# A change to a kernel

A Trainium2 kernel in raw Bass. Each change is traced through the code before it is run; then its result is given, and at the end why.

## The inputs

From the reference program:

~~~python
D_MODEL = 1024
BATCH = 1
SEQ = 512
DEPTH = 2
PLE_DIM = 256
ROPE_THETA = 500000.0
MAX_POS_OFFSET = 4096
A_HEAD_DIM = 64
A_HEADS = D_MODEL // (2 * A_HEAD_DIM)
A_ROT = A_HEAD_DIM // 4
A_PATTERNS = ((128, 1), (512, 4), (2048, 16))
B_HEADS = D_MODEL // 128
B_Q_LORA = 3 * D_MODEL // 8
B_KV_LORA = D_MODEL // 4
B_NOPE = 64
B_ROPE = 32
B_V = 64
C_HEAD_DIM = 64
C_HEADS = D_MODEL // (2 * C_HEAD_DIM)
C_ROT = C_HEAD_DIM // 4
D_FF = 256 * math.ceil(8 * D_MODEL / 3 / 256)
CONV_WIDTH = 3
Q_BLOCK = 128
LN_EPS = 1e-5
RMS_EPS = 1e-6
NEG_INF = -1e30
N_AB = (DEPTH + 1) // 2
N_C = DEPTH // 2
ALPHA = (2 * DEPTH) ** 0.25
BETA = (8 * DEPTH) ** -0.25
A_WIDTH = A_HEADS * A_HEAD_DIM
AB_IN = 3 * A_WIDTH + B_Q_LORA + B_KV_LORA + B_ROPE
AB_MIX = A_WIDTH + B_HEADS * B_V
C_QK = C_HEADS * 2 * C_HEAD_DIM
C_MIX = C_HEADS * 2 * C_HEAD_DIM
N_BRANCH = 4
BRANCH_WIDTH = D_MODEL // N_BRANCH
HEAD_DIM = 64
NSA_HEADS = BRANCH_WIDTH // HEAD_DIM
NSA_CMP_LEN = 32
def setup_inputs(seed=0):
    out = dict(first_inputs(seed))
    for name, value in second_inputs(seed + 1).items():
        if name != "x":
            out[name + "_2"] = value
    return out
def setup_inputs(seed=0):
    import zlib
    import numpy as np
    out = dict(_drawn_inputs(seed))
    spreads = {}
    factors = {'ab_q_norm': 8.0,
     'ab_kv_norm': 8.0,
     'c_subln': 8.0,
     'ffn_conv_b': 7.645,
     'cmp_pos_2': 5.358,
     'cmp_b1_2': 21.996,
     'cmp_b2_2': 8.0}
    for name, (base, spread) in spreads.items():
        noise = np.random.default_rng([zlib.crc32(name.encode()), seed]).standard_normal(out[name].shape)
        drawn = base * np.exp(spread * noise) if base else spread * noise
        out[name] = __import__('jax').numpy.asarray(drawn.astype(out[name].dtype))
    for name, factor in factors.items():
        out[name] = (out[name] * factor).astype(out[name].dtype)
    return out
~~~

## The kernel

This version passes the check below. Parts that the changes do not touch are left out, as marked.

~~~python
import math
from contextlib import ExitStack
import numpy as np
import concourse.bass as bass
from concourse import mybir
F32 = mybir.dt.float32
F32R = mybir.dt.float32r
BF16 = mybir.dt.bfloat16
I32 = mybir.dt.int32
ALU = mybir.AluOpType
ACT = mybir.ActivationFunctionType
AX_X = mybir.AxisListType.X
P = 128
S = 512
D = 1024
KD = D // P
ST = S // P
DEPTH = 2
# ... lines 19 to 33 left out
RING = 2
BLK = 1024
KB = 256
class Tally:
    def __init__(self, keys=()):
        self.value = {}
        for key in keys:
            self.add(key)
    def add(self, key):
        assert key not in self.value, key
# ... lines 44 to 46 left out
def block_plan():
    keys = []
    keys += [("vA", i) for i in range(4)]
    keys += [("lat", t) for t in range(5)] + [("kpe", 0)] + [("qkA", t) for t in range(8)]
    keys += [("qup", i) for i in range(3)] + [("kvk", 0), ("kvv", 0)]
    for layer in range(DEPTH):
# ... lines 53 to 63 stand in the diff
        keys += [("fk", layer, 0), ("w1", layer, 2), ("fk", layer, 1), ("w1", layer, 3)]
        keys += [("pool", layer, t) for t in range(2)] + [("fv", layer, t) for t in range(2)]
        keys += [("conv", layer, t) for t in range(6)] + [("sgate", layer, t) for t in range(8)]
        for n in range(KD):
            keys += [("merge", layer, n, i) for i in range(N_BRANCH)] + [("branch", layer, n)]
        keys += [("out2", layer, n) for n in range(KD)]
    return keys
BLOCKS = block_plan()
AT = {key: n for n, key in enumerate(BLOCKS)}
# ... lines 73 to 97 left out
def weight_stream(a):
# ... lines 99 to 104 left out
    for n, key in enumerate(BLOCKS):
        kind, at = key[0], key[1:]
# ... lines 107 to 149 left out
        else:
            nq, kv, ng, pool, conv, fox, ff, gate, merge = np.split(a["w_in_2"][at[0]], split2[:-1], axis=1)
# ... lines 152 to 217 left out
def table_pack():
# ... lines 219 to 244 left out
    full = np.zeros(P, np.float32)
# ... lines 246 to 290 left out
    for layer in range(DEPTH):
# ... lines 292 to 296 left out
UNITS = attention_units()
# ... lines 298 to 304 left out
    for layer in range(DEPTH):
# ... lines 306 to 308 left out
ROPES_1 = len(ROPES) - 5 * DEPTH
ROPE_AT = {key: n for n, key in enumerate(ROPES)}
# ... lines 311 to 316 left out
CENTRED = (1, 3, 1, 3)
EARLY_RMS = (7, 7, 7)
AHEAD = 2
CONV_BANK = (0, 1, 2, 3, 0, 2)
PLE_BANK, GATE_BANK = (4, 6, 0, 1), (5, 7, 2, 3)
SQUARES_ODD = 6
# ... lines 323 to 328 stand in the diff
    with ctx:
        def sb(name, shape, dt=F32):
            return ctx.enter_context(nc.sbuf_tensor(name, shape, dt))
        def sem(name):
            return ctx.enter_context(nc.semaphore(name))
        REGION = 134
        ring = sb("ring", [P, RING, BLK])
        w_parts = [sb("w_hi", [P, RING, BLK], F32R), sb("w_lo", [P, RING, BLK], F32R)]
# ... lines 337 to 351 left out
        rstd = sb("rstd", [P, 2, S])
        early_sum = rope_tmp[:, 0, :]
        unit = sb("unit", [P, 1])
# ... lines 355 to 366 left out
        banks = ctx.enter_context(nc.psum_tensor("bank", [P, 8, S], F32))
        psum = [banks[:, i, :] for i in range(8)]
        def place(kb, *shape):
            at, n = int(kb * KB), int(np.prod(shape))
            assert at + n <= REGION * KB
            v = region[:, at:at + n]
            if len(shape) == 2:
                return v.rearrange("p (a b) -> p a b", a=shape[0])
            if len(shape) == 3:
                return v.rearrange("p (a b c) -> p a b c", a=shape[0], b=shape[1])
            if len(shape) == 4:
                return v.rearrange("p (a b c d) -> p a b c d", a=shape[0], b=shape[1], c=shape[2])
            return v
        def parts(name, kb, *shape, base=region_at):
            size = 4 * int(np.prod(shape))
            return [nc.alloc_sbuf_tensor_at(f"{name}_{part}", [P, *shape], F32R, offset=base + int(1024 * kb) + i * size)
                    for i, part in enumerate(("hi", "lo"))]
# ... lines 384 to 402 left out
        mix = place(48, KD, S)
# ... lines 404 to 424 left out
        hid = parts("hid", 32, KF, S)
# ... lines 426 to 430 left out
        gained = parts("gained", 80, KD, S)
        p_in_t = place(40 + 2 * hid_kb, 2, S)
        p_parts = parts("p", 0, 2, S, base=prob_at)
# ... lines 434 to 439 stand in the diff
        hid_sum = place(116.5, 2, 2 * CMP_N)
        pool_u, pool_a, pool_b = (place(32 + i * 2 * (PAD + S) / KB, 2, PAD + S) for i in range(3))
        nq = place(64, 2, S)
# ... lines 443 to 446 left out
        decay_k, decay_q0 = parts("decay", 92, S)
# ... lines 448 to 463 left out
        for key, hi, lo in (("fq0", 72, rope_at), ("fq1", 74, rope_at + 4 * S), ("fk0", 76, std_at),
                            ("fk1", 78, region_at + 1024 * 108)):
# ... lines 466 to 471 left out
        full = [sem(f"slot{i}_full") for i in range(RING)]
        split_hi, split_ready = sem("split_hi"), sem("split_ready")
        hi_ready, parts_ready = sem("hi_ready"), sem("parts_ready")
        x_in = [sem(f"x_in{i}") for i in range(KD // 2)]
        hid_hi, hid_parts = sem("hid_hi"), sem("hid_parts")
        later_in, late_in, unit_set = sem("later_in"), sem("late_in"), sem("unit_set")
        half_done, block_done = sem("half_done"), sem("block_done")
        w1_upper = sem("w1_upper")
        inputs_in = sem("inputs_in")
        setup_dve, setup_act = sem("setup_dve"), sem("setup_act")
        link_dve, link_act = sem("link_dve"), sem("link_act")
        v_stored = sem("v_stored")
        rope_raw, rope_split, rope_perm, roped = sem("rope_raw"), sem("rope_split"), sem("rope_perm"), sem("roped")
        rope_freed, rope_sined = sem("rope_freed"), sem("rope_sined")
        lat_raw, qb_stored, kb_stored = sem("lat_raw"), sem("qb_stored"), sem("kb_stored")
        squared, summed, std_ready, normed = sem("squared"), sem("summed"), sem("std_ready"), sem("normed")
        scored, maxed, exped, scaled = sem("scored"), sem("maxed"), sem("exped"), sem("scaled")
        c_summed, c_upper_ready = sem("c_summed"), sem("c_upper_ready")
        second_upper, second_split = sem("second_upper"), sem("second_split")
        turned, pt_stored, weighed, attended = sem("turned"), sem("pt_stored"), sem("weighed"), sem("attended")
        z_ready, mean_ready, centered = sem("z_ready"), sem("mean_ready"), sem("centered")
        z_summed, squares_summed = sem("z_summed"), sem("squares_summed")
        shift_ready, shifted, prescaled, down_out = sem("shift_ready"), sem("shifted"), sem("prescaled"), sem("down_out")
        square_added, late_summed, variance = sem("square_added"), sem("late_summed"), sem("variance")
        x_joined = sem("x_joined")
        drift_turned = sem("drift_turned")
        drift_squared, drift_ready, recentered = sem("drift_squared"), sem("drift_ready"), sem("recentered")
# ... lines 499 to 504 stand in the diff
        c_inverse, c_spread = sem("c_inverse"), sem("c_spread")
        constants_bf = sem("constants_bf")
        stored, prepared, spread = sem("stored"), sem("prepared"), sem("spread")
        compress_step, cleared, gated = sem("compress_step"), sem("cleared"), sem("gated")
        sig_ready, merged, merge_link, x_next = sem("sig_ready"), sem("merged"), sem("merge_link"), sem("x_next")
        out_stored = sem("out_stored")
        T = {}
        T["v"] = Tally([("A", i) for i in range(4)] + [("B", i) for i in range(4)] + [("C", i) for i in range(8)])
# ... lines 513 to 533 left out
        for n in range(C_HEADS):
            T["squared"].add(("C", n)), T["normed"].add(("C", n))
        for g in range(2):
            T["summed"].add(("C", g)), T["std"].add(("C", g))
        plan_ln(2), plan_ln(3)
        for i in range(DEPTH + 1):
            for n in range(KD):
                T["squared"].add(("rms", i, n)), T["normed"].add(("rms", i, n))
# ... lines 542 to 549 stand in the diff
        for layer in range(DEPTH):
            for key in [*[("gained", layer, n) for n in range(KD)], *[("h2", layer, n) for n in range(KD)], ("blocks", layer)]:
                T["parts"].add(key)
            for t in GATE_ORDER:
                T["parts"].add(("branch", layer, t))
        T["second"] = Tally([(key, layer) for layer in range(DEPTH) for key in SECOND_UPPER])
        T["stored"], T["prepared"] = Tally(), Tally()
        for layer in range(DEPTH):
            for key in ["gsig", "fl", "ln", "gcol", "vs", "vw", "hidk", "hidv", "pool0", "pool1", "cmp_exp", "fv0", "fv1",
# ... lines 559 to 576 left out
        def done(key):
            return AT[key] + 1
        def both(parts, at):
            return parts[0][at], parts[1][at]
        @block.sync
        def _(sp):
            for s in range(RING):
                sp.dma_start(ring[:, s, :], dram["weights"][s]).then_inc(full[s], 16)
# ... lines 585 to 590 left out
            with sp.Fori(1, len(BLOCKS) // RING) as it:
                for s in range(RING):
                    sp.wait_ge(split_ready, 2 * RING * it + 2 * (s - RING + 1))
                    sp.dma_start(ring[:, s, :], dram["weights"][RING * it + s]).then_inc(full[s], 16)
            for n in range(len(BLOCKS) // RING * RING, len(BLOCKS)):
                sp.wait_ge(split_ready, 2 * (n - RING + 1))
                sp.dma_start(ring[:, n % RING, :], dram["weights"][n]).then_inc(full[n % RING], 16)
            for n in range(KD):
                sp.wait_ge(normed, T["normed"][("rms", DEPTH, n)])
# ... lines 600 to 602 left out
        def _(pe):
            def half_of(n, h):
                pe.wait_ge(split_ready, 2 * n + (h + 1))
# ... lines 606 to 608 left out
            def passes(bank, lhs, rhs, start, stop):
                pe.matmul(bank, lhs[0], rhs[0], start=start, stop=False, skip_group_check=True)
                pe.matmul(bank, lhs[0], rhs[1], start=False, stop=False, skip_group_check=True)
                return pe.matmul(bank, lhs[1], rhs[0], start=False, stop=stop, skip_group_check=True)
            def cols_of(pair, lo, n):
                return pair[0][:, lo:lo + n], pair[1][:, lo:lo + n]
            def project(key, bank, rhs, ready=None, halfway=None):
                w = arrived(key)
                for k in range(KD):
                    if k == KD // 2:
                        mm.then_inc(half_done, 1)
# ... lines 620 to 622 left out
                    if ready:
                        pe.wait_ge(parts_ready, T["parts"][ready + (k,)])
# ... lines 625 to 628 left out
            def project_half(key, bank, rhs, h):
# ... lines 630 to 632 left out
                mm.then_inc((half_done, block_done)[h], 1)
            def project_pair(first, two_banks, ready):
# ... lines 635 to 637 left out
                for k in range(KD):
# ... lines 639 to 641 left out
                    pe.wait_ge(parts_ready, T["parts"][ready + (k,)])
                    for h in range(2):
                        mm = passes(two_banks[h], cols_of(w[h], k * P, P), moved(k), k == 0, k == KD - 1)
                        if k == KD - 3:
                            mm.then_inc(half_done, 1)
# ... lines 647 to 710 left out
            def heads_in_pairs(units, q, k, v, extra, causal=False, seed=None, between=None, last_rope=None,
# ... lines 712 to 714 left out
                def values(u, h, tiles):
                    g = GROUP_AT[u]
                    opens = not seed or u[0] == "fox"
                    last = 2 * h + 1 if causal else ST - 1
# ... lines 719 to 807 left out
            def residual_norm(i):
# ... lines 809 to 820 left out
                for n in range(SQUARES_ODD if i % 2 else KD - 1, KD):
                    pe.wait_ge(squared, T["squared"][("ln", i, n)])
# ... lines 823 to 830 left out
            def mixer_out(i):
                layer = i // 2
                for n in range(KD):
                    if n >= 4:
                        pe.wait_ge(z_ready, KD * i + n - 3)
                    project(("mixout", layer, n), psum[n % 4][:], moved, ready=("mix", layer) if n == 0 else None)
                    if n == 4:
                        shift_of(i)
# ... lines 839 to 845 stand in the diff
                    for half in range(2):
                        b = n0 + 2 * par + half
                        half_of(4 * it + b, 0)
                        w = both(w_parts, np.s_[:, b % RING, :])
                        for k in range(KD):
                            if k == KD // 2:
                                mm.then_inc(half_done, 1)
# ... lines 853 to 858 stand in the diff
                        gate_and_up(it, par)
                for h in range(2):
                    banks = psum[4:8] if h == 0 else psum[0:4]
                    d0 = AT[("down", layer, h, 0)]
                    def down(b, it, first=False, last=False):
                        half_of(4 * it + (d0 + b), 0)
                        w = both(w_parts, np.s_[:, (d0 + b) % RING, :])
                        if h == 0:
                            pe.wait_ge(hid_parts, 8 * it + (2 * b + 2 + KF * layer))
                        for j in range(2):
                            if j:
                                mm.then_inc(half_done, 1)
                                half_of(4 * it + (d0 + b), 1)
                            tile = both(hid, np.s_[:, 8 * it + (2 * b + j), :])
                            for n in range(4):
                                mm = passes(banks[n][:], cols_of(w, j * S + n * P, P), tile, first and j == 0,
                                            last and j == 1)
# ... lines 876 to 878 left out
                    for b in range(3):
                        down(b, 0, first=(b == 0))
                    if h == 1:
                        shift_of(i)
# ... lines 883 to 888 stand in the diff
                for k in range(2):
                    if k:
                        mm.then_inc(half_done, 1)
                        arrived(key, 1)
                    for n in range(4):
                        mm = passes(psum[PLE_BANK[n]][:], cols_of(w, k * S + n * P, P), both(p_parts, np.s_[:, k, :]), k == 0, k == 1)
                mm.then_inc(block_done, 1)
# ... lines 896 to 913 stand in the diff
                tokens_values([("vA", i) for i in range(4)], moved, [psum[i][:] for i in range(4)], S, 2, ready=("x", 0))
                pe.wait_ge(inputs_in, 16 * N_INPUTS)
                for n in range(5):
# ... lines 917 to 923 left out
                for k in range(KD):
                    if k == 5:
                        arrived(("kpe", 0), 1)
                    mm = passes(psum[1][0:B_QK, :], cols_of(w, k * B_QK, B_QK), moved(k), k == 0, k == KD - 1)
                    if k == 5:
                        mm.then_inc(half_done, 1)
# ... lines 930 to 943 left out
            def mixer_b():
                pe.wait_ge(parts_ready, T["parts"][("lat", 4)])
                for i in range(3):
                    w = arrived(("qup", i))
                    for c in range(2):
# ... lines 949 to 951 left out
                        for k in range(3):
                            if 3 * c + k == 4:
                                mm.then_inc(half_done, 1)
# ... lines 955 to 960 left out
                for j in range(4):
                    if j == 2:
                        mm.then_inc(half_done, 1)
# ... lines 964 to 975 left out
            def heads_ab(kind):
# ... lines 977 to 1003 left out
                heads_in_pairs([u for u in UNITS if u[0] == kind], q, k, v, lambda u: [],
                               last_rope=("qkA", 6) if kind == "A" else None, opened=opened,
                               between=last_keys if kind == "A" else None)
            def mixer_c():
                moved_c = lambda k: both(moving_c, np.s_[:, k, :])
                for half in range(2):
                    pe.wait_ge(x_ple, KD if half else KD - 2)
# ... lines 1011 to 1051 left out
            def compress(layer, i):
# ... lines 1053 to 1055 left out
                for l in range(8):
# ... lines 1057 to 1059 left out
                    at, last = 8 * i + l, i == 3 and l == 7
# ... lines 1061 to 1154 left out
            def heads_second(layer):
# ... lines 1156 to 1184 left out
                heads_in_pairs([u for u in UNITS if len(u) == 3 and u[1] == layer], None, None, v, extra, in_parts=parts_second, causal=True, seed=seed,
                               between=gate_third, second=conv_read, opened=pools_read)
# ... lines 1187 to 1251 left out
        def _(act):
# ... lines 1253 to 1269 left out
            def upper(key, dst, src):
                act.activation(dst, src, ACT.Copy).then_inc(hi_ready, 1)
# ... lines 1272 to 1304 left out
            def attention_c(units):
                turns = [(u, i) for u in units for i in range(ST)]
                def copy_turned(u, i):
# ... lines 1308 to 1311 left out
                    act.activation(pt[:, g % 2, :, i * P:i * P + P], psum[4 + t % 2].rearrange("p (k q) -> p k q", k=ST),
                                   ACT.Copy).then_inc(pt_stored, 1)
                def finish(u):
                    g = GROUP_AT[u]
                    act.wait_ge(weighed, g + 1)
                    act.activation(mix[:, u[1], :], psum[6 + g % 2], ACT.Copy).then_inc(attended, 1)
                    act.activation(square[:, u[1], :], psum[6 + g % 2], ACT.Square).then_inc(squared, 1)
                act.activation(table_in[:, 0:1], col("eps_ln"), ACT.Exp)
                for n, (u, i) in enumerate(turns):
                    t = TURN_AT[(u, i)]
                    act.wait_ge(turned, max(t - 2, first_c))
                    if n == 3:
                        act.wait_ge(block_done, done(("qkC", 15)))
# ... lines 1325 to 1340 left out
            def load_p(layer):
                act.dma_start(p_in_t, dram["p_t"][:, layer * 2 * S:layer * 2 * S + 2 * S].rearrange(
                    "p (t s) -> p t s", t=2)).then_inc(p_loaded, 16)
# ... lines 1344 to 1365 left out
            def mixer_a():
                act.wait_ge(constants_bf, 3)
                for n in range(5):
                    act.wait_ge(block_done, done(("lat", n)))
                    act.activation(lat[:, n, :], psum[n % 4][:], ACT.Copy).then_inc(lat_raw, 1)
                    act.wait_ge(lat_raw, n + 1)
                    act.activation(lat_square[:, n, :], lat[:, n, :], ACT.Square).then_inc(squared, 1)
                act.wait_ge(block_done, done(("kpe", 0)))
                raw_upper(("kpe",), psum[1][0:B_QK, :])
                for t in range(7):
                    act.wait_ge(block_done, done(("qkA", t)))
# ... lines 1377 to 1380 left out
            def mixer_b():
                act.wait_ge(block_done, done(("qup", 0)))
                for r in range(2):
                    raw_upper(("qB", r), psum[r][:], B_QK ** -0.5)
                for h in range(B_HEADS):
                    act.wait_ge(block_done, done(("qup", 1 + h // 4)))
# ... lines 1387 to 1389 left out
                act.wait_ge(block_done, done(("kvk", 0)))
                for h in range(B_HEADS):
                    act.activation(k_b[0:B_NOPE, h, :], psum[h // 2][HD * (h % 2):HD * (h % 2) + HD, :],
                                   ACT.Copy).then_inc(kb_stored, 1)
                values(range(4), ("kvv", 0), lambda i: v_ab[:, i, :], lambda i: psum[4 + i])
            def split_mix(layer, last, tiles):
                act.wait_ge(block_done, done(last))
                for n in tiles:
                    act.wait_ge(normed, T["normed"][("C", n)])
                    upper(("mix", layer, n), moving[0][:, n, :], mix[:, n, :])
            def scaled_ahead(i):
                tiles = z_ffn if i % 2 else z
                act.wait_ge(block_done, done(("down", i // 2, 0, 0) if i % 2 else ("mixout", i // 2, 0)))
                if i % 2:
# ... lines 1404 to 1411 stand in the diff
                    if n < direct(i):
                        act.wait_ge(shifted, T["shifted"][(i, n)])
                    else:
# ... lines 1415 to 1425 left out
                act.activation(drift, psum[5][:], ACT.Copy, scale=1.0 / D).then_inc(drift_ready, 1)
                act.activation(table_in[:, 1:2], col("eps_ln"), ACT.Sqrt)
                act.wait_ge(drift_turned, i + 1)
                act.activation(drift_16[:, :], each_32(std[:, 1, :]), ACT.Square).then_inc(drift_squared, 1)
# ... lines 1430 to 1444 stand in the diff
                        b = COLS["conv_b"] + layer * KF + par
                        act.wait_ge(block_done, 4 * it + (n0 + 2 * par + 1))
                        act.activation(conv_t[:, par, :], psum[par][:], ACT.Identity,
# ... lines 1448 to 1450 left out
                        act.activation(gelu_t[:, par, :], conv_t[:, par, :], ACT.Gelu_apprx_tanh).then_inc(gelu_done, 1)
                        act.wait_ge(hid_ready, 2 * it + (par + 3 + KF * layer))
                        act.activation(hid[0][:, 2 * it + par, :], gelu_t[:, par, :], ACT.Copy).then_inc(hid_hi, 1)
# ... lines 1454 to 1470 stand in the diff
                upper(("x", 1, n), moving_c[0][:, n, :], x[:, n, :])
            def heads_ab(kind):
                if kind == "A":
                    act.activation(table_in[:, 0:1], col("eps_ln"), ACT.Exp)
                def last_keys(n):
                    if n == 2:
                        act.wait_ge(block_done, done(("qkA", 7)))
                        raw_upper(("qkA", 7), psum[7][:], late=True)
                attention([u for u in UNITS if u[0] == kind], masked=kind == "A", between=last_keys if kind == "A" else None)
            def mixer_c():
                for half in range(2):
                    act.wait_ge(block_done, done(("vC", 4 * half + 3)))
                    for st in range(ST):
                        act.activation(v_c[:, st, S * half:S * half + S], psum[4 * (1 - half) + st][:],
                                       ACT.Copy).then_inc(v_stored, 1)
                for t in range(15):
                    if t and c_in_parts(t - 1) is not None:
                        act.wait_ge(c_summed, c_in_parts(t - 1) + 1)
                        act.activation(c_upper[:, t - 1, :], psum[4 + ROPE_AT[("qkC", t - 1)] % 2][:],
                                       ACT.Copy).then_inc(c_upper_ready, 1)
                    act.wait_ge(block_done, done(("qkC", t)))
# ... lines 1492 to 1497 left out
            def gain(i, n):
                if i == 0:
                    act.wait_ge(x_ple, KD * DEPTH - KD + n + 1)
# ... lines 1501 to 1515 left out
            def project_second(layer):
                at = lambda key: act.wait_ge(block_done, done(key))
                def upper_second(key, src, scale=1.0):
                    if key[0] != "f":
                        act.wait_ge(roped, ROPE_AT[(key, layer)] + 1)
                    act.activation(second_parts[key][0][:, :], src, ACT.Copy, scale=scale).then_inc(second_upper, 1)
# ... lines 1522 to 1625 left out
        def _(dve):
# ... lines 1627 to 1659 left out
            def lower(key, pair, src):
                dve.wait_ge(hi_ready, T["parts"][key])
                dve.tensor_tensor(pair[1], src, pair[0].bitcast(F32), ALU.subtract).then_inc(parts_ready, 1)
# ... lines 1663 to 1784 left out
            def latent_norms():
                steps = []
                for j, (name, lo, hi) in enumerate((("q_norm", 0, 3), ("kv_norm", 3, 5))):
# ... lines 1788 to 1791 left out
                    for n in range(lo, hi):
                        def scale(n=n, j=j, gain=col(name, n - lo)):
                            dve.scalar_tensor_tensor(out=lat[:, n, :], in0=lat[:, n, :], scalar=gain,
                                                     in1=rstd[:, j, :], op0=ALU.mult, op1=ALU.mult).then_inc(normed, 1)
# ... lines 1796 to 1800 left out
            def mixed_steps():
                def split(n):
                    dve.wait_ge(block_done, done(("kvv", 0)))
                    dve.wait_ge(attended, GROUP_AT[("A" if n < 4 else "B", n % 4)] + 1)
                    split_here(("mix", 0, n), n, mix[:, n, :])
                return [(0 if n < 4 else ST * (n - 3) + 4, lambda n=n: split(n)) for n in range(KD)]
            def latent_steps():
# ... lines 1808 to 1810 left out
                for n in range(5):
                    def split(n=n):
                        if n == 0:
                            dve.wait_ge(block_done, done(("qkA", 7)))
                            dve.wait_ge(normed, T["normed"][("lat", 4)])
                        split_here(("lat", n), n, lat[:, n, :])
# ... lines 1817 to 1842 left out
            def add_squares(i, n):
                dve.wait_ge(squared, T["squared"][("ln", i, n)])
# ... lines 1845 to 1848 left out
            def residual(i):
                layer = i // 2
                tiles = z_ffn if i % 2 else z
                def bank_of(n):
                    if i % 2 == 0:
                        dve.wait_ge(block_done, done(("mixout", layer, n)))
                        return psum[n % 4][:]
                    if n < 4:
                        dve.wait_ge(block_done, done(("down", layer, 0, KF // 2 - 1)))
# ... lines 1858 to 1860 left out
                    else:
                        dve.wait_ge(block_done, done(("down", layer, 1, KF // 2 - 1)))
                    return psum[n - 4][:]
                def add_product(n):
# ... lines 1865 to 1870 stand in the diff
                    if 0 < n < EARLY:
                        dve.wait_ge(z_ready, KD * i + n + 1)
                        add_early(tiles, n, EARLY, z_summed)
# ... lines 1874 to 1902 left out
            def norm(i):
# ... lines 1904 to 1908 left out
                def lower_biased(n):
                    hi, lo = both(moving, np.s_[:, n, :])
                    dve.wait_ge(hi_ready, T["parts"][("ln", i, n)])
                    dve.scalar_tensor_tensor(out=lo, in0=scaled_bank(i, n), scalar=col(bias, KD * (i // 2) + n),
                                             in1=hi.bitcast(F32), op0=ALU.add, op1=ALU.subtract).then_inc(parts_ready, 1)
                dve.wait_ge(drift_ready, i + 1)
                dve.wait_ge(z_ready, KD * i + KD)
                early, ahead = (2, CENTRED[i]) if i % 2 else (0, CENTRED[i])
# ... lines 1917 to 1919 left out
                dve.wait_ge(summed, T["summed"][("ln", i)])
                link(dve.transpose(scaled_bank(i, 1), psum[7][:]))
                dve.wait_ge(drift_squared, i + 1)
                dve.scalar_tensor_tensor(out=var_16[:, :], in0=each_32(scaled_bank(i, 1)), scalar=1.0 / D, in1=drift_16[:, :],
                                         op0=ALU.mult, op1=ALU.subtract).then_inc(variance, 1)
                for n in range(early, ahead):
                    centre(n)
                dve.wait_ge(std_ready, T["std"][("ln", i)])
# ... lines 1928 to 1930 left out
                dve.wait_ge(centered, sum(CENTRED[:i]) + ahead)
                for n in range(KD):
                    if n >= 2:
                        lower_biased(n - 2)
                        dve.wait_ge(parts_ready, T["parts"][("ln", i, n - 2)])
                    if n >= CENTRED[i]:
                        dve.wait_ge(recentered, KD * i - sum(CENTRED[:i]) + n - CENTRED[i] + 1)
# ... lines 1938 to 1941 left out
                if i % 2:
                    dve.wait_ge(parts_ready, T["parts"][("ln", i, KD - 1)])
# ... lines 1944 to 1949 left out
            def feed_forward(i):
# ... lines 1951 to 1953 left out
                with dve.Fori(0, KF // 2) as it:
                    for par in range(2):
# ... lines 1956 to 1968 left out
                                          ALU.mult).then_inc(hid_ready, 1)
                        dve.wait_ge(hid_hi, 2 * it + f1)
                        tile = 2 * it + par
# ... lines 1972 to 1984 stand in the diff
                        lower_gained(0, n - 1)
                        if n < KD - 1:
                            add_square(0, n - 1)
# ... lines 1988 to 1993 left out
            def lower_x(n):
                lower(("x", 1, n), both(moving_c, np.s_[:, n, :]), x[:, n, :])
            def mixer_c():
                def rope_parts_second(t):
# ... lines 1998 to 2006 left out
                    dve.tensor_tensor(c_lower[:, t, :], bank, c_upper[:, t, :].bitcast(F32), ALU.subtract).then_inc(roped, 1)
# ... lines 2008 to 2013 left out
            def heads_c():
# ... lines 2015 to 2043 left out
                last = len(turns) - 1
# ... lines 2045 to 2047 left out
                for g in range(2):
                    dve.wait_ge(std_ready, T["std"][("C", g)])
# ... lines 2050 to 2061 left out
            def lower_gained(i, n):
                hi, lo = both(gained, np.s_[:, n, :])
                dve.wait_ge(hi_ready, T["parts"][("gained", i, n)])
                if i == 0:
                    dve.wait_ge(x_ple, KD * DEPTH - KD + n + 1)
                dve.scalar_tensor_tensor(out=lo, in0=x[:, n, :], scalar=col("norm2_g", KD * i + n), in1=hi.bitcast(F32),
                                         op0=ALU.mult, op1=ALU.subtract).then_inc(parts_ready, 1)
# ... lines 2069 to 2223 left out
            def heads_second(layer):
                def gate(u, c, i):
# ... lines 2226 to 2228 left out
                attention([u for u in UNITS if len(u) == 3 and u[1] == layer],
                          lambda u: mix[:, (6 if u[0] == "fox" else 0) + u[2], :], causal=True, gate=gate,
                          first=convolution_steps(layer))
            def merge(layer):
                for t in GATE_ORDER:
# ... lines 2234 to 2236 left out
                    dve.tensor_tensor(mix[:, t, :], mix[:, t, :], sg[:, t, :], ALU.mult).then_inc(gated, 1)
# ... lines 2238 to 2240 left out
                with dve.Fori(0, KD // 4) as it:
                    for d in range(4):
# ... lines 2243 to 2258 left out
                        dve.tensor_tensor(lo, t[:, 0, :], hi.bitcast(F32), ALU.subtract).then_inc(merged, 1)
                for n in range(KD):
                    dve.wait_ge(block_done, done(("out2", layer, n)))
# ... lines 2262 to 2281 left out
        def _(pool):
            pool.memset(unit[:, :], 1.0).then_inc(unit_set, 1)
            pool.wait_ge(unit_set, 1)
            def split(s, n, used=None, between=None):
                pool.wait_ge(full[s], 16 * (n // RING) + 16 if isinstance(n, int) else used[0])
                for h, spent in enumerate((half_done, block_done)):
                    at = slice(h * BLK // 2, (h + 1) * BLK // 2)
                    if h and between:
                        between()
                    if used:
                        pool.wait_ge(spent, used[1])
                    pool.tensor_tensor(w_parts[0][:, s, at], ring[:, s, at], unit[:, 0:1].broadcast_to([P, BLK // 2]),
                                       ALU.mult).then_inc(split_hi, 1)
                    pool.wait_ge(split_hi, 2 * n + (h + 1))
                    pool.tensor_tensor(w_parts[1][:, s, at], ring[:, s, at], w_parts[0][:, s, at].bitcast(F32),
                                       ALU.subtract).then_inc(split_ready, 1)
            def split_blocks(lo, hi):
                with pool.Fori(lo // RING, hi // RING) as it:
                    for s in range(RING):
                        split(s, RING * it + s, (16 * it + 16, RING * it + (s - RING + 1)))
            def scale_first(units):
                turns = [(u, i) for u in units for i in range(ST)]
                for n, turn in enumerate(turns):
                    t = TURN_AT[turn]
                    at = 2 * (t % 4)
# ... lines 2307 to 2316 stand in the diff
                for h in range(2):
                    at = slice(h * BLK // 2, (h + 1) * BLK // 2)
                    pool.wait_ge(w1_upper, 8 * key[1] + 2 * key[2] + h + 1)
                    pool.nop().then_inc(split_hi, 1)
                    pool.tensor_tensor(w_parts[1][:, s, at], ring[:, s, at], w_parts[0][:, s, at].bitcast(F32),
                                       ALU.subtract).then_inc(split_ready, 1)
            def split_up_to(lo, hi):
                even = min(-(-lo // RING) * RING, hi)
                for n in range(lo, even):
                    split(n % RING, n, (16 * (n // RING) + 16, n - RING + 1))
                whole = max(hi // RING * RING, even)
                if whole > even:
                    split_blocks(even, whole)
                for n in range(whole, hi):
                    split(n % RING, n, (16 * (n // RING) + 16, n - RING + 1))
# ... lines 2332 to 2350 stand in the diff
                    split_up_to(at, n)
                    split_w1(n)
                    at = n + 1
            split_up_to(at, len(BLOCKS))
# ... lines 2355 to 2365 left out
~~~

## The check

Each version is built for the chip and then run in the instruction-level simulator with its race detector on. The run must end, and the outputs must be finite and agree with the reference within bounds. A version can fail by a data race, a semaphore race, a deadlock, NaN or inf, wrong values, a read of memory that it has not written, or a refusal by the build. The simulator fills memory that was never written with NaN and refuses most reads of bytes that still belong to an earlier tile. The race detector takes semaphore waits and drains, with what follows from them, as order. Queue order serves between TensorE's matmuls and transposes, except in the row-tile case below; on another engine it does not order a compute instruction's write after an earlier compute instruction's read, whatever the distance. It also counts as data races, when nothing orders them, two engines on one PSUM bank and 32-partition quadrant, reads included; two matmuls from different row tiles of one tiling mode into one bank and quadrant; and two Pool instructions in which different Q7 cores both read or both write the same 16 partitions, the cores being counted from each operand's start partition. A wait on an engine's compute instruction covers its earlier compute instructions. Most reads of SBUF or PSUM bytes last written under another tensor's name are refused, padding included.

## Change 1, to the kernel above

~~~diff
--- before.py
+++ after.py
@@ -53,11 +53,11 @@
         if layer == 1:
             keys += [("vC", i) for i in range(8)] + [("qkC", t) for t in range(16)]
         keys += [("mixout", layer, n) for n in range(KD)]
+        keys += [("pleproj", layer, 0)]
         for f in range(KF):
             keys += [("gate", layer, f), ("up", layer, f)]
         keys += [("down", layer, h, i) for h in range(2) for i in range(KF // 2)]
-        keys += [("pleproj", layer, 0)] + [("plegate", layer, n) for n in range(6)]
-        keys += [("pleproj", layer, 1)] + [("plegate", layer, n) for n in range(6, KD)]
+        keys += [("pleproj", layer, 1)] + [("plegate", layer, n) for n in range(KD)]
     for layer in range(DEPTH):
         keys += [("kcvc", layer), ("small", layer), ("kskw", layer), ("vsvw", layer)]
         keys += [("nq", layer, 0), ("nq", layer, 1), ("fq", layer, 0), ("w1", layer, 0), ("fq", layer, 1), ("w1", layer, 1)]
@@ -323,6 +323,7 @@
 C_BANK = (6, 7, 2, 3) + (0, 1, 2, 3) * 3
 C_PARTS = 6
 SECOND_UPPER = ("ks", "kw", "fq0", "nq0", "fq1", "nq1", "fk0", "fk1")
+FIRST_P_BANK = (0, 2, 1, 3)
 GATE_ORDER = (2, 3, 4, 5, 0, 1, 6, 7)
 def build(nc, dram, out):
     ctx = ExitStack()
@@ -434,6 +435,8 @@
         rope_parts = parts("rope", 4, 2, S, base=prob_at)
         late_parts = {"qkA": parts("rope_late_a", 120, S), "qkC": parts("rope_late_c", 60, S)}
         sig_p = place(96, KD, S)
+        first_p_parts = parts("first_p_weights", 64, BLK)
+        first_p = [p_in_t[:, 0, :], p_in_t[:, 1, :], place(132, S), rstd[:, 1, :]]
         kcvc = prob[:, 0, :]
         blocks_x = prob[:, 1:3, :].rearrange("p t (l n) -> p (t l) n", n=CMP_N)
         blocks = nc.alloc_sbuf_tensor_at("blocks", [P, CMP_LEN, 2, 2, CMP_N], F32R, offset=region_at + 32 * 1024)
@@ -499,6 +502,7 @@
         conv_mid, conv_done, gelu_done, hid_ready = (sem("conv_mid"), sem("conv_done"), sem("gelu_done"),
                                                      sem("hid_ready"))
         conv_mid2 = sem("conv_mid2")
+        p_projected, p_kept = sem("p_projected"), sem("p_kept")
         p_loaded, ple_sig, ple_term, x_ple = sem("p_loaded"), sem("ple_sig"), sem("ple_term"), sem("x_ple")
         kpe_spread = sem("kpe_spread")
         inverted, p0_scaled = sem("inverted"), sem("p0_scaled")
@@ -542,8 +546,8 @@
             T["summed"].add(("rms", i)), T["std"].add(("rms", i))
         T["parts"] = Tally([("x", 0, n) for n in range(KD)] + [("lat", n) for n in range(5)])
         for layer in range(DEPTH):
-            keys = [("mix", layer, n) for n in range(KD)] + [("ln", 2 * layer, n) for n in range(KD)]
-            keys += [("p", layer)] + [("ln", 2 * layer + 1, n) for n in range(KD)]
+            keys = [("mix", layer, n) for n in range(KD)] + [("p", layer)] + [("ln", 2 * layer, n) for n in range(KD)]
+            keys += [("ln", 2 * layer + 1, n) for n in range(KD)]
             keys += [("x", 1, n) for n in range(KD if layer == 0 else 0)]
             for key in keys:
                 T["parts"].add(key)
@@ -839,7 +843,9 @@
             def feed_forward(i):
                 layer = i // 2
                 n0 = AT[("gate", layer, 0)]
+                project_first_p(layer)
                 pe.wait_ge(hid_ready, KF * layer + 1)
+                pe.wait_ge(p_kept, 4 * layer + 2)
                 project_pair(n0, (psum[0][:], psum[2][:]), ("ln", i - 1))
                 def gate_and_up(it, par):
                     pe.wait_ge(hid_ready, 2 * it + (par + 1 + KF * layer))
@@ -853,6 +859,7 @@
                                 half_of(4 * it + b, 1)
                             mm = passes(psum[2 * half + par][:], cols_of(w, k * P, P), moved(k), k == 0, k == KD - 1)
                         mm.then_inc(block_done, 1)
+                pe.wait_ge(p_kept, 4 * layer + 4)
                 gate_and_up(0, 1)
                 with pe.Fori(1, KF // 2) as it:
                     for par in range(2):
@@ -883,6 +890,18 @@
                     with pe.Fori(0, 2) as it:
                         for b in range(3, 7):
                             down(b, it)
+            def project_first_p(layer):
+                pe.wait_ge(parts_ready, T["parts"][("p", layer)])
+                half_of(AT[("pleproj", layer, 0)], 1)
+                for n, bank in enumerate(FIRST_P_BANK):
+                    for k in range(2):
+                        mm = passes(psum[bank][:], cols_of(first_p_parts, k * S + n * P, P), both(p_parts, np.s_[:, k, :]),
+                                    k == 0, k == 1)
+                        if (n, k) == (2, 0):
+                            mm.then_inc(half_done, 1)
+                    if n < 3:
+                        mm.then_inc(p_projected, 1)
+                mm.then_inc(block_done, 1)
             def project_p(layer, half):
                 key = ("pleproj", layer, half)
                 w = arrived(key)
@@ -896,18 +915,14 @@
             def per_layer(layer):
                 for n in range(KD):
                     if n == 0:
-                        pe.wait_ge(parts_ready, T["parts"][("p", layer)])
-                        project_p(layer, 0)
+                        project_p(layer, 1)
                         pe.wait_ge(centered, sum(CENTRED[:2 * layer + 2]))
                         pe.wait_ge(drift_ready, 2 * layer + 2)
                         pe.wait_ge(variance, 2 * layer + 2)
                         project_pair(AT[("plegate", layer, 0)], [psum[GATE_BANK[j]][:] for j in range(2)],
                                      ("ln", 2 * layer + 1))
-                    if n == 6:
-                        pe.wait_ge(x_ple, KD * layer + 4)
-                        project_p(layer, 1)
                     if n >= 4:
-                        pe.wait_ge(ple_sig, KD * layer + n - 3)
+                        pe.wait_ge(x_ple, KD * layer + n - 3)
                     if n >= 2:
                         project(("plegate", layer, n), psum[GATE_BANK[n % 4]][:], moved)
             def mixer_a():
@@ -1404,8 +1419,18 @@
                     act.wait_ge(x_joined, i // 2 + 1)
                 for n in range(direct(i), KD):
                     act.activation(tiles[:, n, :], x[:, n, :], ACT.Copy, scale=ALPHA).then_inc(prescaled, 1)
+            def keep_first_p(layer, n):
+                if n < 3:
+                    act.wait_ge(p_projected, 3 * layer + n + 1)
+                else:
+                    act.wait_ge(block_done, done(("pleproj", layer, 0)))
+                act.activation(first_p[n], psum[FIRST_P_BANK[n]][:], ACT.Copy).then_inc(p_kept, 1)
             def norm_squares(i):
                 src = z_ffn if i % 2 else z
+                if i % 2 == 0:
+                    act.wait_ge(p_loaded, 16 * (i // 2 + 1))
+                    act.wait_ge(parts_ready, T["parts"][("mix", i // 2, KD - 1)])
+                    upper(("p", i // 2), p_parts[0][:, :, :], p_in_t)
                 scaled_ahead(i)
                 through_bank = range(1, 4 if i % 2 else KD - 1)
                 for n in range(KD):
@@ -1430,15 +1455,17 @@
                 act.wait_ge(variance, i + 1)
                 act.activation(std_16[:, :], var_16[:, :], ACT.Sqrt, bias=col("eps_ln")).then_inc(std_ready, 1)
                 name = ("ln_mix_b", "ln_ffn_b")[i % 2]
+                if i % 2 == 0:
+                    keep_first_p(i // 2, 0)
                 for n in range(KD):
+                    if i % 2 == 0 and 1 < n < 5:
+                        keep_first_p(i // 2, n - 1)
                     act.wait_ge(normed, T["normed"][("ln", i, n)])
                     act.activation(moving[0][:, n, :], scaled_bank(i, n), ACT.Identity,
                                    bias=col(name, KD * (i // 2) + n)).then_inc(hi_ready, 1)
             def feed_forward(i):
                 layer = i // 2
                 n0 = AT[("gate", layer, 0)]
-                act.wait_ge(p_loaded, 16 * (layer + 1))
-                upper(("p", layer), p_parts[0][:, :, :], p_in_t)
                 with act.Fori(0, KF // 2) as it:
                     for par in range(2):
                         w1 = COLS["conv_w"] + layer * 3 * KF + KF + par
@@ -1454,17 +1481,18 @@
             def per_layer(layer):
                 for n in range(KD):
                     act.wait_ge(block_done, done(("plegate", layer, n)))
-                    act.activation(sig_p[:, n, :], psum[GATE_BANK[n % 4]][:], ACT.Sigmoid).then_inc(ple_sig, 1)
+                    gate = psum[GATE_BANK[n % 4]][:]
+                    act.activation(gate if n < 4 else sig_p[:, n, :], gate, ACT.Sigmoid).then_inc(ple_sig, 1)
                     if n:
                         gain(0, n - 1) if layer else upper_x(n - 1)
                 if layer:
                     gain(0, KD - 1)
                 if layer == 0:
                     upper_x(KD - 1)
-                    act.wait_ge(parts_ready, T["parts"][("p", 0)])
+                    act.wait_ge(x_ple, 4)
                     load_p(1)
                 else:
-                    act.wait_ge(parts_ready, T["parts"][("p", 1)])
+                    act.wait_ge(x_ple, KD + 4)
                     act.dma_start(late, dram["tables"][:, TABS["cos2"]:NTABS]).then_inc(late_in, 16)
             def upper_x(n):
                 act.wait_ge(x_ple, n + 1)
@@ -1865,6 +1893,8 @@
                     dve.tensor_tensor(tiles[:, n, :], bank_of(n), tiles[:, n, :], ALU.add).then_inc(z_ready, 1)
                 if i % 2:
                     dve.wait_ge(x_joined, layer + 1)
+                else:
+                    lower(("p", layer), both(p_parts, np.s_[:, :, :]), p_in_t)
                 for n in range(direct(i)):
                     dve.scalar_tensor_tensor(out=tiles[:, n, :], in0=x[:, n, :], scalar=ALPHA, in1=bank_of(n),
                                              op0=ALU.mult, op1=ALU.add).then_inc(z_ready, 1)
@@ -1972,13 +2002,16 @@
                         dve.tensor_tensor(hid[1][:, tile, :], gelu_t[:, par, :], hid[0][:, tile, :].bitcast(F32),
                                           ALU.subtract).then_inc(hid_parts, 1)
                 join_parts().then_inc(x_joined, 1)
-                lower(("p", layer), both(p_parts, np.s_[:, :, :]), p_in_t)
             def per_layer(layer):
                 for n in range(KD):
                     dve.wait_ge(ple_sig, KD * layer + n + 1)
-                    dve.wait_ge(block_done, done(("pleproj", layer, n // 4)))
-                    bank = psum[PLE_BANK[n % 4]][:]
-                    dve.tensor_tensor(bank, sig_p[:, n, :], bank, ALU.mult).then_inc(ple_term, 1)
+                    dve.wait_ge(block_done, done(("pleproj", layer, 1)))
+                    if n < 4:
+                        dve.wait_ge(p_kept, 4 * layer + n + 1)
+                        bank, other = psum[GATE_BANK[n]][:], first_p[n]
+                    else:
+                        bank, other = psum[PLE_BANK[n % 4]][:], sig_p[:, n, :]
+                    dve.tensor_tensor(bank, other, bank, ALU.mult).then_inc(ple_term, 1)
                     dve.wait_ge(ple_term, KD * layer + n + 1)
                     dve.tensor_tensor(x[:, n, :], x[:, n, :], bank, ALU.add).then_inc(x_ple, 1)
                     if layer and n:
@@ -2307,10 +2340,25 @@
                     pool.wait_ge(inverted, n + 1)
                     pool.tensor_tensor(blend_slot(t, 0), blend_slot(t, 0), rownorm[:, at:at + 1].broadcast_to([P, S]),
                                        ALU.mult).then_inc(p0_scaled, 1)
-            def recentre(i, last=KD):
+            def split_first_p(layer):
+                n = AT[("pleproj", layer, 0)]
+                pool.wait_ge(full[n % RING], 16 * (n // RING) + 16)
+                for h in range(2):
+                    at = slice(h * BLK // 2, (h + 1) * BLK // 2)
+                    pool.tensor_tensor(first_p_parts[0][:, at], ring[:, n % RING, at], unit[:, 0:1].broadcast_to([P, BLK // 2]),
+                                       ALU.mult).then_inc(split_hi, 1)
+                    pool.wait_ge(split_hi, 2 * n + (h + 1))
+                    pool.tensor_tensor(first_p_parts[1][:, at], ring[:, n % RING, at], first_p_parts[0][:, at].bitcast(F32),
+                                       ALU.subtract).then_inc(split_ready, 1)
+            def recentre_even(i):
+                n = AT[("up", i // 2, 0)]
+                split(n % RING, n, (16 * (n // RING) + 16, done(("mixout", i // 2, KD - 2))),
+                      lambda: recentre(i, CENTRED[i], CENTRED[i] + 3))
+                recentre(i, CENTRED[i] + 3, KD)
+            def recentre(i, first, last):
                 tiles = z_ffn if i % 2 else z
                 pool.wait_ge(drift_ready, i + 1)
-                for n in range(KD - 1 if last is None else CENTRED[i], last or KD):
+                for n in range(first, last):
                     pool.tensor_tensor(tiles[:, n, :], tiles[:, n, :], drift, ALU.subtract).then_inc(recentered, 1)
             def split_w1(n):
                 key, s = BLOCKS[n], n % RING
@@ -2332,19 +2380,24 @@
             for s in range(RING):
                 split(s, s)
             def recentre_odd(i):
-                recentre(i, KD - 1)
+                recentre(i, CENTRED[i], KD - 1)
                 n = AT[("plegate", i // 2, 1)]
-                split(n % RING, n, (16 * (n // RING) + 16, n - RING + 1), lambda: recentre(i, None))
+                split(n % RING, n, (16 * (n // RING) + 16, n - RING + 1), lambda: recentre(i, KD - 1, KD))
             at = RING
-            for key, between in ((("gate", 0, 0), lambda: recentre(0)), (("pleproj", 0, 0), lambda: recentre_odd(1)),
-                                 (("mixout", 1, 0), lambda: scale_first([u for u in UNITS if u[0] == "C"])),
-                                 (("gate", 1, 0), lambda: recentre(2)), (("pleproj", 1, 0), lambda: recentre_odd(3))):
-                ahead = 1 if key[0] == "mixout" else RING
-                split_up_to(at, AT[key] + ahead)
-                at = AT[key] + ahead
-                between()
-                if key[0] == "pleproj":
-                    at += 1
+            for layer in range(DEPTH):
+                if layer:
+                    split_up_to(at, AT[("mixout", layer, 0)] + 1)
+                    at = AT[("mixout", layer, 0)] + 1
+                    scale_first([u for u in UNITS if u[0] == "C"])
+                split_up_to(at, AT[("pleproj", layer, 0)])
+                split_first_p(layer)
+                n = AT[("gate", layer, 0)]
+                split_up_to(n, n + 1)
+                recentre_even(2 * layer)
+                at = n + 2
+                split_up_to(at, AT[("plegate", layer, 1)])
+                recentre_odd(2 * layer + 1)
+                at = AT[("plegate", layer, 2)]
             for layer in range(DEPTH):
                 for i in range(4):
                     n = AT[("w1", layer, i)]
~~~

### Trace

1. The hunks, in order.
- `block_plan`: `("pleproj", layer, 0)` moves between mixout and gate; all eight `plegate` blocks follow `("pleproj", layer, 1)`.
- `FIRST_P_BANK = (0, 2, 1, 3)`: PSUM banks.
- `first_p_parts` at region 64 KiB; `first_p` = two halves of `p_in_t`, `place(132, S)`, `rstd[:, 1, :]`.
- Semaphores `p_projected`, `p_kept`.
- Tally: `("p", layer)` now sits between mix and the even ln.
- PE: `project_first_p`, `p_kept` waits, reordered `per_layer`.
- ACT: `keep_first_p`, the early upper half of p, in-place sigmoid for n < 4, later waits before two DMAs.
- DVE: `lower(("p"...))` moves into the even `residual`; `per_layer` selects its operands.
- Pool: `split_first_p`, `recentre_even`, ranged `recentre`, new driver loop.

2. Block numbers. Blocks before mixout number 4+5+1+8+3+2 = 23. D_FF = 2816, so KF = 22. Layer 0: mixout 23..30, pleproj0 31, gate 32, up 33, down 76..97, pleproj1 98, plegate 99..106. Layer 1: vC 107..114, qkC 115..130, mixout 131..138, pleproj0 139, gate 140, up 141, down 184..205, pleproj1 206, plegate 207..214. The total is unchanged, so later blocks keep their numbers. The ffn loops take slots from `b % RING` and `(d0 + b) % RING` and add 4*it or 8-tile strides consistently, so the parity shift is absorbed.

3. Pool and ring. `split_first_p(0)` waits for `full[1]` at 16*15+16 = 256, the sixteenth load of slot 1. SP loads block 31 after split_ready 60, reached by block 29. The split raises split_hi and split_ready to 63 and 64. SP reloads slot 1 with block 33 after `2 * (33 - 1)` = 64, so the ring read is finished.

4. Can block 33 overwrite live `w_parts`? Block 31 used `first_p_parts`, so slot 1's last user is block 29. `done(("mixout", 0, 6))` is 30, and both half_done and block_done are tested against it. Block 32 waits for 31, the end of block 30. In layer 1, block 141 waits for 138, after block 137. Block 34 then waits for 33, after block 32's half. The reused slots are closed.

5. Does Pool stall the PE? `project_first_p` needs only split_ready 64. Pool's next waits, 31 and 30, are mixout completions. The mid-block `recentre(i, 1, 4)` waits for drift_ready, whose PE sums precede block 31. No edge returns from block 33. `recentre(i, 4, 8)` completes the original seven increments: n = 1,2,3 then 4..7 for CENTRED[0] = 1. Odd norms give 3..6 and then 7, as their count formula needs. For block 100, Pool waits for 99, which `project_p(0, 1)` supplies before the pair of blocks 99 and 100. There is no cycle.

6. PE counts for block 31: half_done once at `(n, k) == (2, 0)`, block_done once at the end, p_projected three times. `half_of(..., 1)` required both split halves. ACT waits for 3*layer+n+1 for three tiles and block_done 32 for the fourth. Layer 1 uses 4, 5, 6 and block_done 140. The counts agree.

7. Banks 0 and 2 are reused by the gate/up pair. PE waits `p_kept, 4 * layer + 2`, covering copies 0 and 1 from banks 0 and 2. It waits for 4*layer+4 before `gate_and_up(0, 1)` takes banks 1 and 3. ACT emits copy 0 before its loop and copies 1, 2, 3 at n = 2, 3, 4; none waits for a gate block. Hence neither overwrite nor deadlock appears.

8. Could writing banks 1 and 3 before ln hit `scaled_bank`? The definition is left out. DVE waits for parts n-2 before writing n, which fits two alternating banks. The earlier pair already wrote 0 and 2 after only ln tile 0, so those are unlikely scaled banks; 1 and 3 were written only after every ln tile, so that argument does not cover them. This stays unresolved. The Trainium skill's page on PSUM makes any two engines on one bank and quadrant at once a collision, so it matters.

9. Parts tally. ACT waits for all mix `parts_ready` and p_loaded before its p upper. DVE's p lower follows in even `residual`, before ln lowers. Thus hi_ready and parts_ready both follow mix, p, ln. Can old mix increments satisfy the p wait? No: the target includes the new one, and all mix increments are already complete. The issue place of `load_p(0)` is left out; load 1 is issued at the end of layer 0's `per_layer`, before it is needed.

10. Storage. hid is 2*44 KiB from 32, ending at 120. `first_p_parts` occupies 64..72, hid hi tiles 16..19. ACT first reaches those at it = 8, after gate blocks that follow block 31 on PE. Writing and reading use the same tensor name. Before Pool writes, its preceding split of block 30 waited for block_done 29, so attention is complete. mix ends exactly at 64. The placement of z is left out.

11. If `hid_kb` is 44, `p_in_t` is 128..132 and `first_p[2]` is 132..134, ending exactly at REGION. Does copy 0 overwrite p before DVE reads it? PE first waits for `parts_ready` of p, so p_projected follows that read. The kept tiles lie beyond hid. `rstd[:, 1, :]` must survive an odd norm; its LN use is left out, so nothing printed settles that.

12. Is the copy legal, and is `p_parts` early enough? ACT may read PSUM and write SBUF. `p_parts` lies on prob storage; the full mix wait follows attention. Its previous lifetime already crossed ffn, but the added interval over the even norm depends partly on unseen aliases.

13. `per_layer`, n = 0: ACT sigmoids bank 5 in place, DVE waits ple_sig and p_kept, multiplies it with `first_p[0]`, waits ple_term, then adds to x. Each `tensor_tensor` has one PSUM input; the Trainium skill's PSUM page permits at most one for VectorE. fp32 writes are legal. PE plegate 4 reuses bank 5 only at x_ple 1. Middle n = 5 uses sig_p and PLE bank 6; last n = 7 uses bank 1. PLE banks receive only half 1, before the pair, so removing the old x_ple wait loses nothing.

14. The following users: vC half 0 writes banks 4..7 after x_ple 6. Terms n = 4, 5 occupied 4 and 6, and gates n = 4, 5 occupied 5 and 7, so these are finished. Half 1 waits for 8. `load_p(1)` waits x_ple 4, after both p_in_t kept tiles are read; the late DMA waits KD+4, after all four. sig_p tiles 4..7 overlap gained lo, but each lower of n-1 follows the x_ple that consumed that sigmoid.

15. All printed counters and reuse waits close. The riskiest new access is PE's early write of banks 0..3; `p_kept` closes its exit, while its entry partly depends on left-out `scaled_bank` and sum code. Next come the `rstd[:, 1, :]` lifetime and aliases of z. None is shown to fail, so the forecast is a pass, with a PSUM race as the main residual risk.

Verdict before the run: it passes the check (chance of passing: 75 in 100).

### Result

The version passed the check. It also gave the right result on a Trainium2 chip.

## Why change 1 passed

A near version failed with a semaphore race:

~~~text
SemaphoreRace: DVE (I-12878) waits for semaphore $104 hi_ready >= 20, which can be met by Activation (I-10712) (incremented it to 20) and also by DVE (I-12876) (incremented it to 21): on hardware the wait may pass after either.
~~~

From that version to this one:

~~~diff
--- before.py
+++ after.py
@@ -1430,4 +1430,5 @@
                 if i % 2 == 0:
                     act.wait_ge(p_loaded, 16 * (i // 2 + 1))
+                    act.wait_ge(parts_ready, T["parts"][("mix", i // 2, KD - 1)])
                     upper(("p", i // 2), p_parts[0][:, :, :], p_in_t)
                 scaled_ahead(i)
~~~

The easiest break is `hi_ready`, a counter that ACT and DVE share. The tally gives x 1..8, lat 9..13, layer 0's mix 14..21, and now `("p", 0)` 22. Layer 0's mix tiles are split by `split_here` on DVE, so DVE itself produces counts 14 to 21.

The change moves ACT's `upper(("p", i // 2), ...)` from `feed_forward` to the start of even `norm_squares`. With only the `p_loaded` wait it can run among those splits. The near version's message shows it: ACT took the count to 20, DVE's own increment made 21, and a DVE wait for 20, the target of mix tile 6, could pass on either. The pair is likely the early p `upper` and the `split_here` of mix tile 6.

Here `act.wait_ge(parts_ready, T["parts"][("mix", i // 2, KD - 1)])` holds ACT until `parts_ready` is 21. The lower part of mix tile 7 is then written, and every DVE wait on a mix upper part has passed. Count 22 can only be p's. The tally matches this order, and DVE's `lower(("p", layer), ...)` in `residual` comes before the ln lowers.

The rule behind the message is that a wait must not be one that an increment it did not count can meet, unless that increment is ordered after the wait or after the increments that the wait counted.

The trace in hindsight. Step 9 decided it: it names ACT's wait for all mix `parts_ready` and the order mix, p, ln. It tests only whether mix increments could satisfy p's wait; the near version shows the reverse, p's increment meeting a mix wait. ACT's wait closes the reverse; the direction that step 9 tested is closed by the target itself, which includes the new increment. The last step ranks other accesses as riskiest and does not name this one.

Step 8 (`scaled_bank`), step 10 (placement of z), step 11 (`rstd[:, 1, :]`) and step 12 (aliases of `p_parts`) rested on left-out lines. The passing run settles them for the simulator's race and value checks, and the chip run gave the right result.

To carry over. When an increment of a counter shared by two engines is moved earlier, check that it is ordered after each of the other engine's waits that did not count it, or after the increments that such a wait counted, as well as that its own wait has the right target and tally position.
